# A change to a kernel

A Trainium2 kernel in raw Bass. Each change is traced through the code before it is run; then its result is given, and at the end why.

## The inputs

From the reference program:

~~~python
D_MODEL = 1024
BATCH = 1
SEQ = 256
DEPTH = 2
GROUP_WIDTH = D_MODEL // 2
D_MIX = 3 * GROUP_WIDTH
ATTN_HEADS = 4
ATTN_HEAD_DIM = GROUP_WIDTH // (2 * ATTN_HEADS)
Q_BLOCK = 128
SSD_HEAD_DIM = 64
SSD_HEADS = GROUP_WIDTH // SSD_HEAD_DIM
SSD_GROUPS = 2
SSD_STATE = 128
SSD_CONV = 4
SSD_CHUNK = 128
SSD_XBC = GROUP_WIDTH + 2 * SSD_GROUPS * SSD_STATE
SC_WIDTH = GROUP_WIDTH
SC_CONV = 3
D_FF = 2816
N_EXPERTS = 8
TOP_K = 2
D_FF_EXPERT = 3584
MOE_BLOCK = 256
EPS = 1e-6
QK_WIDTH = ATTN_HEADS * 2 * ATTN_HEAD_DIM
IN_WIDTHS = (QK_WIDTH, QK_WIDTH, ATTN_HEADS * 2 * ATTN_HEAD_DIM,
             GROUP_WIDTH, SSD_XBC, SSD_HEADS,
             SC_WIDTH, SC_WIDTH, SC_WIDTH)
IN_COLS = sum(IN_WIDTHS)
IN_SPLITS = tuple(int(v) for v in np.cumsum(IN_WIDTHS)[:-1])
kernel_name = 'hymba_style_diffattn_ssd_shortconv_moe'
~~~

The reference program's inputs, by name, type and shape:

~~~text
x: float32 [1, 256, 1024]
c: float32 [1, 1024]
w_mod: float32 [2, 1024, 6144]
b_mod: float32 [2, 6144]
norm_mix_pre: float32 [2, 1024]
norm_mix_post: float32 [2, 1024]
norm_ffn_pre: float32 [2, 1024]
norm_ffn_post: float32 [2, 1024]
w_in: float32 [2, 1024, 4616]
w_out: float32 [2, 1536, 1024]
lambda_qk: float32 [2, 4, 64]
attn_subln: float32 [2, 128]
ssd_conv_w: float32 [2, 4, 1024]
ssd_conv_b: float32 [2, 1024]
ssd_dt_bias: float32 [2, 8]
ssd_a_log: float32 [2, 8]
ssd_d: float32 [2, 8]
ssd_norm: float32 [2, 512]
sconv_w: float32 [2, 3, 512]
ffn_w1: float32 [1, 1024, 2816]
ffn_w3: float32 [1, 1024, 2816]
ffn_w2: float32 [1, 2816, 1024]
moe_router: float32 [1, 1024, 8]
moe_w1: float32 [1, 8, 1024, 3584]
moe_w3: float32 [1, 8, 1024, 3584]
moe_w2: float32 [1, 8, 3584, 1024]
~~~

## The kernel

This version passes the check below. Parts that the changes do not touch are left out, as marked.

~~~python
import math
from contextlib import ExitStack
import concourse.bass as bass
from concourse import mybir
ALU = mybir.AluOpType
ACT = mybir.ActivationFunctionType
AX = mybir.AxisListType
F32 = mybir.dt.float32
F32R = mybir.dt.float32r
I32 = mybir.dt.int32
U32 = mybir.dt.uint32
P = 128
EPS = 1e-6
NEG = -1e30
D = 1024
SEQ = 256
DEPTH = 2
GW = D // 2
HEADS = 4
HD = GW // (2 * HEADS)
SH, SP_, SG, SN = 8, 64, 2, 128
XBC = GW + 2 * SG * SN
SCONV, CCONV = 3, 4
FF = 2816
NE = 8
FE = 3584
KT = D // P
TT = SEQ // P
NM = 6 * KT
OFF = dict(q=0, k=GW, v=2 * GW, z=3 * GW, xbc=4 * GW, dt=4 * GW + XBC)
OFF["gb"] = OFF["dt"] + SH
OFF["gc"] = OFF["gb"] + GW
OFF["u"] = OFF["gc"] + GW
SLOT = 2048
RING = 7
STAGES = 3
JSTAGES = 6
LEAD = 3
FCH = 512
NCH = FE // FCH
JOB_SLOTS = NCH * 6
EXTRA = 3
NJOB = NE + EXTRA
NQ = FF // 256
NMOD = NM // 2
FIRST_MOD = 2 * KT // 2
OUTS = [("xbc", 0), ("xbc", 1), ("xbc", 2), ("xbc", 3), ("q", 0), ("q", 1), ("k", 0), ("k", 1),
        ("v", 0), ("v", 1), ("gc", 0), ("gc", 1), ("u", 0), ("u", 1), ("gb", 0), ("gb", 1),
        ("z", 0), ("z", 1)]
NOUT = len(OUTS)
TOKEN_MAJOR = ("v", "z")
WOUT_ORDER = [4, 5, 2, 3, 0, 1]
NU = HEADS * TT
AFTER_OUT = {
    0: [("dt", 0), ("conv", 0)], 1: [("conv", 1)], 2: [("conv", 2)], 3: [("conv", 3), ("cum", 0)],
    5: [("tok", 0)], 7: [("decay", 0)],
    9: [("ssd", 0), ("soft", 0)],
    10: [("decay", 1), ("soft", 1), ("pt", 0)],
    11: [("pv", 0), ("soft", 2), ("pt", 1)],
    12: [("ssd", 1), ("pv", 1), ("soft", 3), ("pt", 2)],
    13: [("pv", 2), ("soft", 4), ("pt", 3)],
    14: [("pv", 3), ("soft", 5), ("pt", 4)],
    15: [("sconv", 0), ("pv", 4), ("soft", 6), ("pt", 5)],
    16: [("pv", 5), ("soft", 7), ("pt", 6)],
    17: [("pv", 6), ("ssdnorm", 0), ("pt", 7)],
}
def schedule():
    s = []
    staged = [DEPTH * (NOUT + len(WOUT_ORDER)) + 3 * NQ]
    def split(l=0):
        if staged[0]:
            staged[0] -= 1
            s.append(("split", l, 0))
    def mods(l, a, b):
        for i in range(a, b):
            s.append(("mod", l, i))
            s.append(("modcol", l, i))
    mods(0, 0, FIRST_MOD)
    s.append(("modfin", 0, 0))
    for _ in range(LEAD):
        split()
    next_mod = 0
    for l in range(DEPTH):
        s.append(("norm", l, 0))
        m = FIRST_MOD if l == 0 else next_mod
        first = m
        for i in range(NOUT):
            s.append(("out", l, i))
            split(l)
            if first < m <= NMOD:
                s.append(("modcol", l, m - 1))
            if m < NMOD:
                s.append(("mod", l, m))
            m += 1
            s.extend((name, l, j) for name, j in AFTER_OUT.get(i, []))
        s.append(("modfin", l, 1))
        for n in range(len(WOUT_ORDER)):
            if n == 1:
                s.append(("pv", l, 7))
                s.append(("ssdT", l, 0))
            if n == 3:
                s.append(("attn", l, 0))
            if n == 4:
                s.append(("grow", l, 0))
            s.append(("wout", l, n))
            split(l)
        s.append(("post", l, 0))
        s.append(("norm", l, 1))
        s.append(("grow", l, 1))
        if l == 0:
            for q in range(NQ + 1):
                if q < NQ:
                    s.append(("up", l, q))
                    split(l)
                    s.append(("gate", l, q))
                    split(l)
                if q:
                    s.append(("down", l, q - 1))
                    split(l)
                if q:
                    mods(1, next_mod, next_mod + 2)
                    next_mod += 2
                    if next_mod == FIRST_MOD:
                        s.append(("modfin", 1, 0))
            s.append(("post", l, 1))
    return s
RMS = ["pre_mix", "ssd", "attn", "post_mix", "pre_ffn", "post_ffn"]
RMS_OF = dict(pre_mix=D, ssd=GW // SG, attn=2 * HD, post_mix=D, pre_ffn=D, post_ffn=D)
def lam_init(layer):
    return 0.8 - 0.6 * math.exp(-0.3 * layer)
def build(nc, x, c, w_mod, b_mod, norm_mix_pre, norm_mix_post, norm_ffn_pre, norm_ffn_post,
          w_in, w_out, lambda_qk, attn_subln, ssd_conv_w, ssd_conv_b, ssd_dt_bias,
          ssd_a_log, ssd_d, ssd_norm, sconv_w, ffn_w1, ffn_w3, ffn_w2,
          moe_router, moe_w1, moe_w3, moe_w2, out):
    def k_rows(w, k0, nk, col, n):
        return w.rearrange("(t p) n -> p t n", p=P)[:, k0:k0 + nk, col:col + n]
    def out_slot(l, i):
        kind, half = OUTS[i]
        if kind in TOKEN_MAJOR:
            return k_rows(w_in[l], half * 4, 4, OFF[kind], 512)
        return k_rows(w_in[l], 0, KT, OFF[kind] + 256 * half, 256)
    SCHED = schedule()
    of_step = {"out": out_slot,
               "wout": lambda l, n: k_rows(w_out[l], 2 * WOUT_ORDER[n], 2, 0, D),
               "up": lambda l, q: k_rows(ffn_w1[0], 0, KT, q * 256, 256),
               "gate": lambda l, q: k_rows(ffn_w3[0], 0, KT, q * 256, 256),
               "down": lambda l, q: k_rows(ffn_w2[0], 2 * q, 2, 0, D)}
    staged_src = [of_step[name](l, i) for name, l, i in SCHED if name in of_step]
    ND = len(staged_src)
    stream = []
    n_mod = n_st = 0
    for name, l, i in SCHED:
        if name == "mod":
            stream.append((True, n_mod, k_rows(w_mod[l], 0, KT, i * 256, 256)))
            n_mod += 1
        elif name == "split":
            stream.append((False, n_st, staged_src[n_st]))
            n_st += 1
    NS = len(stream)
    stream_of = [n for n, (is_mod, _, _) in enumerate(stream) if not is_mod]
    stream_of_mod = [n for n, (is_mod, _, _) in enumerate(stream) if is_mod]
    assert n_st == ND and not any(m for m, _, _ in stream[-RING:])
    JOB = []
    for _ch in range(NCH + 1):
        if _ch < NCH:
            JOB += [("w1", _ch, 0), ("w1", _ch, 1), ("w3", _ch, 0), ("w3", _ch, 1)]
        if _ch:
            JOB += [("w2", _ch - 1, 0), ("w2", _ch - 1, 1)]
    assert len(JOB) == JOB_SLOTS and JOB_SLOTS % RING == 0 and JOB_SLOTS % JSTAGES == 0
    w1_v = moe_w1[0].rearrange("e (t p) n -> e p t n", p=P)
    w3_v = moe_w3[0].rearrange("e (t p) n -> e p t n", p=P)
    w2_v = moe_w2[0].rearrange("e (t p) n -> e p t n", p=P)
    def job_source(e, kind, ch, half):
        if kind == "w2":
            return w2_v[bass.ds(e, 1), :, ch * 4 + half * 2:ch * 4 + half * 2 + 2, :].rearrange("e p t n -> (e p) t n")
        v = w1_v if kind == "w1" else w3_v
        return v[bass.ds(e, 1), :, half * 4:half * 4 + 4, ch * FCH:(ch + 1) * FCH].rearrange("e p t n -> (e p) t n")
    with ExitStack() as ctx:
        def sb(name, shape, dt=F32, stack=ctx):
            return stack.enter_context(nc.sbuf_tensor(name, shape, dt))
        def sem(name):
            return ctx.enter_context(nc.semaphore(name))
        with ExitStack() as loading:
            ring = sb("weight_ring", [P, RING, SLOT], F32, loading)
        ring_lo = sb("lo_ring", [P, RING, SLOT], F32R)
        st_hi = [sb(f"stage_hi{i}", [P, SLOT], F32R) for i in range(STAGES)]
        x_tok = sb("x_tok", [P, TT, D])
        xn = sb("xn", [P, TT, D])
        h_hi = sb("h_hi", [P, KT, SEQ], F32R)
        h_lo = sb("h_lo", [P, KT, SEQ], F32R)
        qk = sb("qk", [P, KT, SEQ])
        praw = sb("praw", [P, 3, P])
        pcol = sb("pcol", [P, 3 * P])
        gate_row = sb("gate_row", [P, D])
        modc = sb("modc", [P, DEPTH, NM])
        acol = sb("acol", [P, DEPTH, 2, KT])
        gcol = sb("gcol", [P, DEPTH, 2, KT])
        subc = sb("subc", [P, DEPTH])
        macc = sb("macc", [P, 2, 256])
        c_act = sb("c_act", [P, KT])
        ident = sb("ident", [P, P])
        ones = sb("ones", [P, P])
        upper = sb("upper", [P, P])
        strict = sb("strict", [P, P])
        maskT = sb("maskT", [P, P])
        maskq = sb("maskq", [P, 2, P])
        iota = sb("iota", [P, P])
        neghalf = sb("neghalf", [P, 8])
        small = sb("small", [P, 3, DEPTH * SH])
        lamq = sb("lamq", [P, DEPTH, 4, HD])
        lamp = sb("lamp", [P, DEPTH, 2, HD])
        lams = sb("lams", [P, DEPTH, 2])
        lame = sb("lame", [P, DEPTH, 2])
        nlam = sb("nlam", [P, DEPTH])
        aexp = sb("aexp", [P, DEPTH * SH])
        wdt = sb("wdt", [P, DEPTH, KT, SH])
        wrt = sb("wrt", [P, KT, NE])
        sumsq = sb("sumsq", [P, DEPTH * len(RMS), 8])
        msq = sb("msq", [P, DEPTH * len(RMS), 8])
        rstd = sb("rstd", [P, DEPTH * len(RMS), 8])
        lix = sb("lix", [P, TT, NE], U32)
        ejob = sb("ejob", [P, NJOB], I32)
# ... lines 223 to 226 left out
        PADX = CCONV - 1
        PADU = SCONV - 1
# ... lines 229 to 272 left out
        a_hi = m("a_hi", [P, 4, P], F32R)
        a_lo = m("a_lo", [P, 4, P], F32R)
        y_e = m("y_e", [P, D])
        sel = m("sel", [P, TT, P], F32R)
        selg = m("selg", [P, TT, P])
        selgT = m("selgT", [P, TT, P])
        lg, lmx, oh1, oh2, msk, gts = (m(n, [P, TT, NE]) for n in ("lg", "lmx", "oh1", "oh2", "msk", "gts"))
        lixf = m("lixf", [P, TT, 2])
        ldel, led, lden, lg1, lg2 = (m(n, [P, TT]) for n in ("ldel", "led", "lden", "lg1", "lg2"))
        posj, mskj, gtsj = (m(n, [P, TT, NJOB + 1]) for n in ("posj", "mskj", "gtsj"))
        cnts, over, ranki, rank = (m(n, [P, NE]) for n in ("cnts", "over", "ranki", "rank"))
        ohk = m("ohk", [P, EXTRA, NE])
        pick = m("pick", [P, TT, EXTRA, NE])
        epick = m("epick", [P, EXTRA, NE])
        ejobf = m("ejobf", [P, NJOB])
        njf = m("njf", [P, 1])
        ht_hi = h_hi[:].rearrange("p k s -> p (k s)").rearrange("p (t d) -> p t d", t=TT)
        ht_lo = h_lo[:].rearrange("p k s -> p (k s)").rearrange("p (t d) -> p t d", t=TT)
        ps = ctx.enter_context(nc.psum_tensor("ps", [P, 8, 512], F32))
        def pair(b):
            return ps[:, b:b + 2, :].rearrange("p b n -> p (b n)")
        def mod_bank(l, i):
            return 3 if l and i < FIRST_MOD else 2
        SSDB = 3
        DTC, ACC, ALC, CBC = 0, 16, 32, 256
        UPB, GATEB, TPB, YB = 0, 1, 2, 4
        FREE = [3, 6, 7, 3]
        landed = [sem(f"weights_landed{i}") for i in range(RING)]
        hi_ready = sem("hi_ready")
        lo_ready = sem("lo_ready")
        st_used = sem("st_used")
        macc_ready = sem("macc_ready")
        mcol_done = sem("mcol_done")
        x_landed = sem("x_landed")
        par_landed = sem("par_landed")
        consts = sem("consts")
        zeroed = sem("zeroed")
        parT = sem("parT")
        pars = sem("pars")
        c_ready = sem("c_ready")
        lam_s = sem("lam_s")
        lam_e = sem("lam_e")
        mod_ready = sem("mod_ready")
        grow_done = sem("grow_done")
        grow_ready = sem("grow_ready")
        ss_ready = sem("ss_ready")
        rstd_ready = sem("rstd_ready")
        xn_ready = sem("xn_ready")
        xnT_ready = sem("xnT_ready")
        hT_ready = sem("hT_ready")
        hh_ready = sem("hh_ready")
        hl_ready = sem("hl_ready")
        proj_done = sem("proj_done")
# ... lines 326 to 398 left out
        def rq(l, name):
            return l * len(RMS) + RMS.index(name)
        def col(tile, row):
            return pcol[:, tile * P + row:tile * P + row + 1]
        def cols(tile, row, n):
            return pcol[:, tile * P + row:tile * P + row + n]
        ROW_BMOD = 8
        GAIN = {"pre_mix": 0, "post_mix": 16, "pre_ffn": 32, "post_ffn": 48}
        ROW_CW = 64
        ROW_CB, ROW_SW, ROW_SN, ROW_AS = 0, 16, 40, 48
        DT_BIAS, A_LOG, D_SKIP = range(3)
        NOUT_Z = OUTS.index(("z", 1)) + 1
        NOUT_V = OUTS.index(("v", 1)) + 1
        NOUT_GB = OUTS.index(("gb", 1)) + 1
        @block.sync
        def _(sp):
            sp.dma_start(x_tok[:], x.rearrange("b (t p) d -> p (b t) d", p=P)).then_inc(x_landed, 16)
            for n, (_, _, src) in enumerate(stream):
                if n >= RING:
                    was_mod, i, _ = stream[n - RING]
                    sp.wait_ge(macc_ready if was_mod else st_used, i + 1)
                sp.dma_start(ring[:, n % RING, :].rearrange("p (a b) -> p a b", a=src.shape[1]),
                             src).then_inc(landed[n % RING], 16)
            def load_expert(job, e):
                for i, (kind, ch, half) in enumerate(JOB):
                    s = (NS + i) % RING
                    sp.wait_ge(st_used, job * JOB_SLOTS + (ND + i - RING + 1))
                    src = job_source(e, kind, ch, half)
                    sp.dma_start(ring[:, s, :].rearrange("p (a b) -> p a b", a=src.shape[1]),
                                 src).then_inc(landed[s], 16)
# ... lines 429 to 438 left out
            sp.wait_ge(stored, 16)
        @block.gpsimd
        def _(pool):
            nc.gpsimd.memset(ones[:], 1.0)
            nc.gpsimd.memset(neghalf[:], -0.5)
            nc.gpsimd.memset(maskq[:], 0.0)
            nc.gpsimd.memset(maskT[:], 0.0)
            nc.gpsimd.memset(ident[:], 0.0)
            nc.gpsimd.drain()
            nc.gpsimd.affine_select(out=ident[:], in_=ident[:], compare_op=ALU.not_equal, fill=1.0,
                                    base=0, pattern=[[-1, P]], channel_multiplier=1)
            nc.gpsimd.affine_select(out=upper[:], in_=ones[:], compare_op=ALU.is_ge, fill=0.0,
                                    base=0, pattern=[[1, P]], channel_multiplier=-1)
            nc.gpsimd.affine_select(out=strict[:], in_=ones[:], compare_op=ALU.is_gt, fill=0.0,
                                    base=0, pattern=[[1, P]], channel_multiplier=-1)
            nc.gpsimd.affine_select(out=maskT[:], in_=maskT[:], compare_op=ALU.is_ge, fill=NEG,
                                    base=0, pattern=[[1, P]], channel_multiplier=-1)
            nc.gpsimd.affine_select(out=maskq[:, 1, :], in_=maskq[:, 1, :], compare_op=ALU.is_ge, fill=NEG,
                                    base=0, pattern=[[-1, P]], channel_multiplier=1)
            nc.gpsimd.iota(iota[:], pattern=[[1, P]], base=0, channel_multiplier=0,
                           allow_small_or_imprecise_dtypes=True)
            nc.gpsimd.drain().then_inc(consts, 1)
            def serve_rms(l, name, n):
                r = rq(l, name)
                pool.wait_ge(ss_ready, r + 1)
                nc.gpsimd.tensor_scalar(msq[:, r, 0:n], sumsq[:, r, 0:n], 1.0 / RMS_OF[name], EPS, ALU.mult, ALU.add)
                nc.gpsimd.drain()
                nc.gpsimd.tensor_tensor(rstd[:, r, 0:n], msq[:, r, 0:n], neghalf[:, 0:n],
                                        ALU.pow).then_inc(rstd_ready, 1)
            for name, l, i in SCHED:
                if name == "norm":
                    serve_rms(l, ("pre_mix", "pre_ffn")[i], TT)
                elif name == "ssdnorm":
                    serve_rms(l, "ssd", TT * SG)
                elif name == "attn":
                    serve_rms(l, "attn", TT * HEADS)
                elif name == "post":
                    serve_rms(l, ("post_mix", "post_ffn")[i], TT)
                elif name == "sconv":
                    pool.wait_ge(proj_out, NOUT * l + NOUT_GB)
                    nc.gpsimd.memset(uT[:, :, 0:PADU], 0.0)
                    nc.gpsimd.tensor_tensor(uT[:, :, PADU:], uT[:, :, PADU:], gcT[:], ALU.mult)
                    nc.gpsimd.drain()
                    for j in range(4):
                        nc.gpsimd.tensor_scalar(gcT[:, j, :], uT[:, j, 0:SEQ],
                                                col(2, ROW_SW + 12 * l + j), None, ALU.mult)
                    for k in range(1, SCONV):
                        for j in range(4):
                            nc.gpsimd.tensor_scalar(s_tap, uT[:, j, k:k + SEQ],
                                                    col(2, ROW_SW + 12 * l + 4 * k + j), None, ALU.mult)
                            nc.gpsimd.drain()
                            nc.gpsimd.tensor_tensor(gcT[:, j, :], gcT[:, j, :], s_tap, ALU.add)
                            nc.gpsimd.drain()
                    nc.gpsimd.tensor_tensor(gbT[:], gcT[:], gbT[:], ALU.mult)
                    nc.gpsimd.drain().then_inc(sconv_ready, 1)
            serve_rms(DEPTH - 1, "post_ffn", TT)
        @block.scalar
        def _(act):
# ... lines 497 to 514 left out
            for l in range(DEPTH):
                act.dma_start(wdt[:, l], k_rows(w_in[l], 0, KT, OFF["dt"], SH)).then_inc(par_landed, 16)
            act.dma_start(wrt[:], k_rows(moe_router[0], 0, KT, 0, NE)).then_inc(par_landed, 16)
            act.wait_ge(pars, 1)
            nc.scalar.activation(c_act[:], cols(0, 0, KT), ACT.Silu).then_inc(c_ready, 1)
            nc.scalar.activation(aexp[:], small[:, A_LOG, :], ACT.Exp)
            act.wait_ge(lam_s, 1)
            nc.scalar.activation(lame[:], lams[:], ACT.Exp).then_inc(lam_e, 1)
            def squares(l, name, parts, scratch):
                r = rq(l, name)
                for i, a in enumerate(parts):
                    if i and i % len(scratch) == 0:
                        nc.scalar.drain()
                    nc.scalar.activation(scratch[i % len(scratch)], a, ACT.Square, accum_out=sumsq[:, r, i:i + 1])
                nc.scalar.drain().then_inc(ss_ready, 1)
            xn_scratch = [xn[:, t, :] for t in range(TT)]
            def copy_projection(l, i):
                kind, half = OUTS[i]
                if kind in TOKEN_MAJOR and not half:
                    return
                act.wait_ge(proj_done, NOUT * l + i + 1)
                if kind == "v":
# ... lines 537 to 546 left out
            for name, l, i in SCHED:
                if name == "split":
                    n, k = stream_of[n_split], n_split
                    act.wait_ge(landed[n % RING], 16 * (n // RING + 1))
                    if k >= STAGES:
                        act.wait_ge(st_used, k - STAGES + 1)
                    nc.scalar.copy(st_hi[k % STAGES][:], ring[:, n % RING, :]).then_inc(hi_ready, 1)
                    n_split += 1
                elif name == "norm":
# ... lines 556 to 648 left out
            nc.scalar.activation(led[:], ldel[:], ACT.Exp).then_inc(r_exp, 1)
            nc.scalar.mul(selgT[:], maskq[:, 0:1, :].to_broadcast([P, TT, P]), 0.0).then_inc(sgt_ready, 1)
            def gathered_hi(job):
                for g in range(2):
                    act.wait_ge(gat_done, job * 4 + (g + 1))
                    nc.scalar.copy(xe_hi[:, 4 * g:4 * g + 4, :],
                                   ps[:, FREE[g], :].rearrange("p (k n) -> p k n", k=4)).then_inc(xh_ready, 1)
# ... lines 656 to 659 left out
            with act.Fori(0, n_jobs) as job:
                def split(i):
                    n = NS + i
                    act.wait_ge(landed[n % RING], job * (16 * JOB_SLOTS // RING) + 16 * (n // RING + 1))
                    act.wait_ge(st_used, job * JOB_SLOTS + (ND + i - JSTAGES + 1))
                    nc.scalar.copy(jst_hi[i % JSTAGES][:], ring[:, n % RING, :]).then_inc(hi_ready, 1)
                def silu(ch):
                    act.wait_ge(m_up, job * NCH + (ch + 1))
                    if ch:
                        act.wait_ge(m_ac, job * NCH + ch)
                    nc.scalar.activation(m_silu[:], ps[:, UPB, :], ACT.Silu).then_inc(m_sl, 1)
                def transposed(ch):
                    act.wait_ge(m_tp, job * NCH + (ch + 1))
                    nc.scalar.copy(a_hi[:], ps[:, TPB, :].rearrange("p (k n) -> p k n", k=4)).then_inc(m_th, 1)
# ... lines 674 to 701 left out
        def _(dve):
# ... lines 703 to 715 left out
            nc.vector.drain()
            dve.wait_ge(c_ready, 1)
            def per_head(a):
                return a.unsqueeze(2).to_broadcast([P, SH, SP_])
            def heads(a):
                return a.rearrange("p (h n) -> p h n", h=SH)
            def raw(a):
                return a.bitcast(F32)
            def norm(l, s):
                n = 2 * l + s
                r = rq(l, ("pre_mix", "pre_ffn")[s])
# ... lines 727 to 730 left out
                for g in range(5):
                    if g < 4:
                        dve.wait_ge(xnT_ready, 4 * n + g + 1)
                        for j in range(2):
                            kt = 2 * g + j
                            nc.vector.tensor_scalar(hT[:, kt, :], ps[:, 4 + g % 2, j * SEQ:(j + 1) * SEQ],
                                                    acol[:, l, s, kt:kt + 1], modc[:, l, 3 * KT * s + kt:3 * KT * s + kt + 1],
                                                    ALU.mult, ALU.add)
                        nc.vector.drain().then_inc(hT_ready, 1)
# ... lines 740 to 743 left out
            def post_norm(l, s, name, parts):
                r = rq(l, name)
                dve.wait_ge(rstd_ready, r + 1)
                dve.wait_ge(grow_ready, 2 * l + s + 1)
                for t in range(TT):
                    nc.vector.scalar_tensor_tensor(out=xn[:, t, :], in0=parts[t], scalar=rstd[:, r, t:t + 1],
                                                   in1=gate_row[:], op0=ALU.mult, op1=ALU.mult)
                nc.vector.drain()
                nc.vector.tensor_tensor(x_tok[:], x_tok[:], xn[:], ALU.add)
                nc.vector.drain().then_inc(x_ready, 1)
            n_split = n_macc = 0
            for name, l, i in SCHED:
                if name == "split":
                    n, k = stream_of[n_split], n_split
                    dve.wait_ge(hi_ready, k + 1)
                    if k >= STAGES:
                        dve.wait_ge(st_used, k - STAGES + 1)
                    nc.vector.tensor_tensor(ring_lo[:, n % RING, :], ring[:, n % RING, :], raw(st_hi[k % STAGES][:]),
                                            ALU.subtract).then_inc(lo_ready, 1)
                    n_split += 1
                elif name == "mod":
                    n = stream_of_mod[n_macc]
                    dve.wait_ge(landed[n % RING], 16 * (n // RING + 1))
                    if n_macc >= 2:
                        dve.wait_ge(mcol_done, n_macc - 1)
                    w = ring[:, n % RING, :].rearrange("p (k n) -> p k n", k=KT)
                    acc = macc[:, n_macc % 2, :]
                    for k in range(KT):
                        if k:
                            nc.vector.drain()
                            nc.vector.scalar_tensor_tensor(out=acc, in0=w[:, k, :], scalar=c_act[:, k:k + 1], in1=acc,
                                                           op0=ALU.mult, op1=ALU.add)
                        else:
                            nc.vector.tensor_scalar(acc, w[:, k, :], c_act[:, k:k + 1], None, ALU.mult)
                    nc.vector.drain().then_inc(macc_ready, 1)
                    n_macc += 1
                elif name == "modfin":
                    a, b = (0, 2 * KT) if i == 0 else (2 * KT, NM)
                    dve.wait_ge(mcol_done, NMOD * l + b // 2)
                    nc.vector.tensor_tensor(modc[:, l, a:b], ps[:, mod_bank(l, a // 2), a:b],
                                            cols(0, ROW_BMOD + NM * l + a, b - a), ALU.add)
                    nc.vector.drain()
                    for s, (pre, post) in enumerate((("pre_mix", "post_mix"), ("pre_ffn", "post_ffn"))):
                        o = 3 * KT * s
                        if s == i:
                            nc.vector.scalar_tensor_tensor(out=acol[:, l, s], in0=modc[:, l, o + KT:o + 2 * KT], scalar=1.0,
                                                           in1=cols(1, GAIN[pre] + KT * l, KT), op0=ALU.add, op1=ALU.mult)
                        if i:
                            nc.vector.tensor_tensor(gcol[:, l, s], modc[:, l, o + 2 * KT:o + 3 * KT],
                                                    cols(1, GAIN[post] + KT * l, KT), ALU.mult)
                    nc.vector.drain().then_inc(mod_ready, 1)
                elif name == "norm":
                    norm(l, i)
                elif name == "conv":
                    dve.wait_ge(proj_out, NOUT * l + i + 1)
                    if i == 0:
                        nc.vector.memset(xbcT[:, :, 0:PADX], 0.0)
                        nc.vector.drain()
                    if 4 * l + i > 0:
                        dve.wait_ge(conv_done, 4 * l + i)
                    for k in range(CCONV):
                        for j in range(2):
                            ct = 2 * i + j
                            w = col(1, ROW_CW + 8 * CCONV * l + 8 * k + ct)
                            if k == 0:
                                nc.vector.tensor_scalar(cacc[:, j, :], xbcT[:, ct, 0:SEQ], w,
                                                        col(2, ROW_CB + 8 * l + ct), ALU.mult, ALU.add)
                            else:
                                nc.vector.scalar_tensor_tensor(out=cacc[:, j, :], in0=xbcT[:, ct, k:k + SEQ], scalar=w,
                                                               in1=cacc[:, j, :], op0=ALU.mult, op1=ALU.add)
                        last = nc.vector.drain()
                    last.then_inc(conv_acc, 1)
                elif name == "dt":
                    dve.wait_ge(dt_mm, l + 1)
                    bias = small[:, DT_BIAS, SH * l:SH * (l + 1)].unsqueeze(1).to_broadcast([P, TT, SH])
                    nc.vector.tensor_tensor(dtr[:], ps[:, SSDB, DTC:DTC + TT * SH].rearrange("p (t h) -> p t h", t=TT),
                                            bias, ALU.add)
# ... lines 821 to 843 left out
                    nc.vector.drain()
                    an = aexp[:, SH * l:SH * (l + 1)].unsqueeze(1).to_broadcast([P, TT, SH])
                    nc.vector.scalar_tensor_tensor(out=dA[:], in0=dtr[:], scalar=-1.0, in1=an, op0=ALU.mult, op1=ALU.mult)
                    nc.vector.drain().then_inc(dt_ready, 1)
# ... lines 848 to 1036 left out
            def select(job, table_job):
                for t in range(TT):
                    one = lambda a: a[:, t, bass.ds(table_job, 1)]
                    nc.vector.tensor_scalar(sel[:, t, :], iota[:], one(posj), one(mskj), ALU.is_equal, ALU.mult)
                    nc.vector.tensor_scalar(selg[:, t, :], iota[:], one(posj), one(gtsj), ALU.is_equal, ALU.mult)
                nc.vector.drain().then_inc(sel_ready, 1)
            def gathered_lo(job):
                for g in range(2):
                    dve.wait_ge(gat_done, job * 4 + (g + 3))
                    nc.vector.tensor_copy(xe_lo[:, 4 * g:4 * g + 4, :],
                                          ps[:, FREE[2 + g], :].rearrange("p (k n) -> p k n", k=4)).then_inc(xl_ready, 1)
            def scattered(job):
                for g in range(4):
                    t, half = g // 2, g % 2
                    dve.wait_ge(sca_done, job * 4 + (g + 1))
                    y = y_moe[:, t, half * 512:(half + 1) * 512]
                    nc.vector.tensor_tensor(y, y, ps[:, FREE[g], :], ALU.add).then_inc(sca_out, 1)
            select(0, 0)
            gathered_lo(0)
            with dve.Fori(0, n_jobs) as job:
                def split(i):
                    n = NS + i
                    dve.wait_ge(hi_ready, job * JOB_SLOTS + (ND + i + 1))
                    nc.vector.tensor_tensor(ring_lo[:, n % RING, :], ring[:, n % RING, :], raw(jst_hi[i % JSTAGES][:]),
                                            ALU.subtract).then_inc(lo_ready, 1)
                def product(ch):
                    dve.wait_ge(m_sl, job * NCH + (ch + 1))
                    dve.wait_ge(m_gt, job * NCH + (ch + 1))
                    nc.vector.tensor_tensor(m_act[:, ch % 2, :], m_silu[:], ps[:, GATEB, :], ALU.mult).then_inc(m_ac, 1)
                def transposed(ch):
                    dve.wait_ge(m_th, job * NCH + (ch + 1))
                    nc.vector.tensor_tensor(a_lo[:], ps[:, TPB, :].rearrange("p (k n) -> p k n", k=4), raw(a_hi[:]),
                                            ALU.subtract).then_inc(m_tl, 1)
                for i in range(4):
                    split(i)
                for ch in range(1, NCH + 1):
                    o = 4 if ch == 1 else 6 * ch - 2
                    split(o)
                    product(ch - 1)
# ... lines 1076 to 1078 left out
                    if ch < NCH:
# ... lines 1080 to 1086 left out
                        split(o + 5)
                    else:
                        transposed(ch - 1)
                        gathered_lo(job + 1)
# ... lines 1091 to 1094 left out
        def _(pe):
            used = [0]
            def weights(l, name, i):
                k = used[0]
                used[0] += 1
                pe.wait_ge(lo_ready, k + 1)
                a = staged_src[k].shape[1]
                return [s.rearrange("p (a b) -> p a b", a=a)
                        for s in (st_hi[k % STAGES][:], ring_lo[:, stream_of[k] % RING, :])]
            mm = nc.tensor.matmul
            def product(dst, left, right, start, stop):
                (lh, ll), (rh, rl) = left, right
                mm(dst, lh, rh, start=start, stop=False)
                mm(dst, lh, rl, start=False, stop=False)
                return mm(dst, ll, rh, start=False, stop=stop)
            pe.wait_ge(par_landed, 18 * 16)
            pe.wait_ge(consts, 1)
            pe.wait_ge(zeroed, 1)
            for i in range(3):
                last = nc.tensor.transpose(ps[:, 7, i * P:(i + 1) * P], praw[:, i, :], ident[:])
            last.then_inc(parT, 1)
            def mix_parts(tile, t):
                s = slice(t * P, (t + 1) * P)
                if tile >= 8:
                    return sc_hi[:, tile - 8, s], sc_lo[:, tile - 8, s]
                return h_hi[:, tile, s], h_lo[:, tile, s]
            n_mcol = 0
            for name, l, i in SCHED:
                if name == "modcol":
                    b = mod_bank(l, i)
                    if i == 0 and l:
                        pe.wait_ge(x_ready, 2 * l - 1)
                    if i == FIRST_MOD:
                        pe.wait_ge(mod_ready, 2 * l + 1)
                    pe.wait_ge(macc_ready, n_mcol + 1)
                    for j in range(2):
                        last = mm(ps[:, b, 2 * i + j:2 * i + j + 1], macc[:, n_mcol % 2, j * P:(j + 1) * P], ones[:, 0:1],
                                  start=True, stop=True)
                    last.then_inc(mcol_done, 1)
                    n_mcol += 1
                elif name == "norm":
                    n = 2 * l + i
                    pe.wait_ge(xn_ready, n + 1)
                    for g in range(4):
                        if g >= 2:
                            pe.wait_ge(hT_ready, 4 * n + g - 1)
                        for j in range(2):
                            for t in range(TT):
                                kt = 2 * g + j
                                last = nc.tensor.transpose(ps[:, 4 + g % 2, j * SEQ + t * P:j * SEQ + (t + 1) * P],
                                                           xn[:, t, kt * P:(kt + 1) * P], ident[:])
                        last.then_inc(xnT_ready, 1)
                    pe.wait_ge(hl_ready, 4 * n + 4)
                elif name == "out":
                    kind, half = OUTS[i]
                    n = NOUT * l + i
                    if kind in TOKEN_MAJOR:
                        if half == 0 and n:
                            pe.wait_ge(proj_out, n)
                        wh, wl = weights(l, name, i)
                        for t in range(TT):
                            for k in range(4):
                                kt = 4 * half + k
                                s = slice(t * P, (t + 1) * P)
                                last = product(ps[:, t, :], (h_hi[:, kt, s], h_lo[:, kt, s]), (wh[:, k, :], wl[:, k, :]),
                                               kt == 0, kt == KT - 1)
                        last.then_inc(st_used, 1)
                        if half:
                            nc.tensor.drain().then_inc(proj_done, 2)
                    else:
                        if n >= 2:
                            pe.wait_ge(proj_out, n - 1)
# ... lines 1167 to 1174 left out
                elif name == "dt":
                    for t in range(TT):
                        for k in range(KT):
                            last = mm(ps[:, SSDB, DTC + SH * t:DTC + SH * (t + 1)], hT[:, k, t * P:(t + 1) * P], wdt[:, l, k, :],
                                      start=(k == 0), stop=(k == KT - 1))
                    last.then_inc(dt_mm, 1)
                elif name == "cum":
                    pe.wait_ge(dt_ready, l + 1)
                    for t in range(TT):
                        mm(ps[:, SSDB, ACC + SH * t:ACC + SH * (t + 1)], upper[:], dA[:, t, :], start=True, stop=True)
                    mm(ps[:, SSDB, ALC:ALC + SH], ones[:], dA[:, 0, :], start=True, stop=True).then_inc(cum_done, 1)
                elif name == "tok":
                    pe.wait_ge(conv_done, 4 * l + 4)
# ... lines 1188 to 1194 left out
                elif name == "decay":
                    if i == 0:
                        pe.wait_ge(tok_act, l + 1)
                    else:
                        pe.wait_ge(y_out, 2 * l + 1)
                        pe.wait_ge(state_ready, l + 1)
                    for h in range(SH):
                        mm(pair(4)[:, h * P:(h + 1) * P], dA[:, i, h:h + 1].to_broadcast([P, P]), upper[:],
                           start=True, stop=True)
                    for g in range(SG):
# ... lines 1205 to 1260 left out
                elif name == "grow":
                    if i == 0:
                        pe.wait_ge(mod_ready, 2 * l + 2)
                        pe.wait_ge(mixf_ready, 2 * l + 1)
                    else:
# ... lines 1266 to 1270 left out
                elif name == "wout":
                    r = WOUT_ORDER[i]
                    if i == 0:
                        pe.wait_ge(proj_out, NOUT * (l + 1))
                        pe.wait_ge(mod_ready, 2 * l + 2)
                        pe.wait_ge(mt_ready, 2 * l + 2)
                    if i % 2 == 0:
# ... lines 1278 to 1288 left out
                elif name in ("up", "gate"):
# ... lines 1290 to 1292 left out
                    if i:
                        pe.wait_ge(f_ac if b else f_sl, i)
                    wh, wl = weights(l, name, i)
                    for j in range(2):
# ... lines 1297 to 1300 left out
                    last.then_inc(st_used, 1)
                    nc.tensor.drain().then_inc(f_gt if b else f_up, 1)
                elif name == "down":
                    wh, wl = weights(l, name, i)
# ... lines 1305 to 1320 left out
            for g in range(4):
# ... lines 1322 to 1327 left out
                if g == 1:
# ... lines 1329 to 1332 left out
                    mm(ps[:, 6, 32:40], ones[:], msk[:, 0, :], start=True, stop=False)
                    mm(ps[:, 6, 32:40], ones[:], msk[:, 1, :], start=False, stop=True).then_inc(pos_done, 1)
            pe.wait_ge(htok_l, 4)
            for half in range(2):
                last = mm(ps[:, YB + half, :], maskq[:, 0, :], y_moe[:, 0, 0:512], start=True, stop=True)
            last.then_inc(m_dn, 1)
            def gather(job):
                pe.wait_ge(sel_ready, job + 1)
                for g in range(4):
                    if g == 3:
                        pe.wait_ge(xh_ready, job * 2 + 1)
                    src = (ht_hi, ht_lo)[g // 2]
                    for k in range(4):
                        kt = 4 * (g % 2) + k
                        for t in range(TT):
                            last = mm(ps[:, FREE[g], k * P:(k + 1) * P], src[:, t, kt * P:(kt + 1) * P], sel[:, t, :],
                                      start=(t == 0), stop=(t == TT - 1))
                    last.then_inc(gat_done, 1)
            def scatter(job):
                pe.wait_ge(ye_out, job + 1)
                pe.wait_ge(sgt_ready, job + 1)
                for g in range(4):
                    t, half = g // 2, g % 2
                    if g == 3:
                        pe.wait_ge(sca_out, job * 4 + 1)
                    mm(ps[:, FREE[g], :], selgT[:, t, :], y_e[:, half * 512:(half + 1) * 512],
                       start=True, stop=True).then_inc(sca_done, 1)
            pe.wait_ge(routed, 1)
            n_jobs = pe.value_load(njob[0:1, 0:1], min_val=NE, max_val=NJOB)
            gather(0)
            with pe.Fori(0, n_jobs) as job:
                slot = [0]
                def job_weights(kind):
                    i = slot[0]
                    assert JOB[i][0] == kind
                    pe.wait_ge(lo_ready, job * JOB_SLOTS + (ND + i + 1))
                    slot[0] += 1
                    a = 2 if kind == "w2" else 4
                    return [s.rearrange("p (a b) -> p a b", a=a)
                            for s in (jst_hi[i % JSTAGES][:], ring_lo[:, (NS + i) % RING, :])]
                def transpose(ch):
                    pe.wait_ge(m_ac, job * NCH + (ch + 1))
                    for k in range(4):
                        last = nc.tensor.transpose(ps[:, TPB, k * P:(k + 1) * P], m_act[:, ch % 2, k * P:(k + 1) * P], ident[:])
                    last.then_inc(m_tp, 1)
                pe.wait_ge(xh_ready, job * 2 + 2)
                pe.wait_ge(xl_ready, job * 2 + 2)
                for ch in range(NCH + 1):
                    if ch < NCH:
                        for b, kind in ((UPB, "w1"), (GATEB, "w3")):
                            if ch:
                                pe.wait_ge(m_sl if b == UPB else m_ac, job * NCH + ch)
                            for kh in range(2):
                                wh, wl = job_weights(kind)
# ... lines 1387 to 1390 left out
                                last.then_inc(st_used, 1)
                            nc.tensor.drain().then_inc(m_up if b == UPB else m_gt, 1)
                            if ch and b == UPB:
                                transpose(ch - 1)
# ... lines 1395 to 1421 left out
_INS = ["x", "c", "w_mod", "b_mod", "norm_mix_pre", "norm_mix_post", "norm_ffn_pre", "norm_ffn_post",
# ... lines 1423 to 1425 left out
_OUTS = [((1, SEQ, D), "float32")]
def kernel(**inputs):
# ... lines 1428 to 1433 left out
    for name in _INS:
        a = _np.ascontiguousarray(inputs[name])
        arrays[f"in_{name}_dram"] = a
        args.append(nc.dram_tensor(f"in_{name}_dram", a.shape, _mybir.dt.from_np(a.dtype), kind="ExternalInput").ap())
    for i, (shape, dtype) in enumerate(_OUTS):
        dt = _mybir.dt.from_np(_np.dtype(dtype))
        args.append(nc.dram_tensor(f"out_{i}_dram", shape, dt, kind="ExternalOutput").ap())
# ... lines 1441 to 1444 left out
~~~

## The check

Each version is built for the chip and then run in the instruction-level simulator with its race detector on. The run must end, and the outputs must be finite and agree with the reference within bounds. A version can fail by a data race, a semaphore race, a deadlock, NaN or inf, wrong values, a read of memory that it has not written, or a refusal by the build. The simulator fills memory that was never written with NaN and refuses most reads of bytes that still belong to an earlier tile. The race detector takes semaphore waits and drains, with what follows from them, as order. Queue order serves between TensorE's matmuls and transposes, except in the row-tile case below; on another engine it does not order a compute instruction's write after an earlier compute instruction's read, whatever the distance. It also counts as data races, when nothing orders them, two engines on one PSUM bank and 32-partition quadrant, reads included; two matmuls from different row tiles of one tiling mode into one bank and quadrant; and two Pool instructions in which different Q7 cores both read or both write the same 16 partitions, the cores being counted from each operand's start partition. A wait on an engine's compute instruction covers its earlier compute instructions. Most reads of SBUF or PSUM bytes last written under another tensor's name are refused, padding included.

## Change 1, to the kernel above

~~~diff
--- before.py
+++ after.py
@@ -32,7 +32,7 @@
 OFF["gc"] = OFF["gb"] + GW
 OFF["u"] = OFF["gc"] + GW
 SLOT = 2048
-RING = 7
+RING = 6
 STAGES = 3
 JSTAGES = 6
 LEAD = 3
@@ -75,25 +75,29 @@
         for i in range(a, b):
             s.append(("mod", l, i))
             s.append(("modcol", l, i))
+    waiting = []
+    def finish_pmod():
+        while waiting:
+            s.append(("modcol",) + waiting.pop(0))
+    def pmod(l, i):
+        finish_pmod()
+        s.append(("pmod", l, i))
+        waiting.append((l, i))
     mods(0, 0, FIRST_MOD)
     s.append(("modfin", 0, 0))
     for _ in range(LEAD):
         split()
-    next_mod = 0
     for l in range(DEPTH):
         s.append(("norm", l, 0))
-        m = FIRST_MOD if l == 0 else next_mod
-        first = m
         for i in range(NOUT):
             s.append(("out", l, i))
             split(l)
-            if first < m <= NMOD:
-                s.append(("modcol", l, m - 1))
-            if m < NMOD:
-                s.append(("mod", l, m))
-            m += 1
+            if l == 0 and FIRST_MOD + i < NMOD:
+                pmod(l, FIRST_MOD + i)
             s.extend((name, l, j) for name, j in AFTER_OUT.get(i, []))
-        s.append(("modfin", l, 1))
+        if l == 0:
+            finish_pmod()
+            s.append(("modfin", 0, 1))
         for n in range(len(WOUT_ORDER)):
             if n == 1:
                 s.append(("pv", l, 7))
@@ -112,16 +116,18 @@
                 if q < NQ:
                     s.append(("up", l, q))
                     split(l)
+                    pmod(1, 2 * q)
                     s.append(("gate", l, q))
                     split(l)
+                    pmod(1, 2 * q + 1)
                 if q:
                     s.append(("down", l, q - 1))
                     split(l)
-                if q:
-                    mods(1, next_mod, next_mod + 2)
-                    next_mod += 2
-                    if next_mod == FIRST_MOD:
-                        s.append(("modfin", 1, 0))
+            pmod(1, NMOD - 2)
+            pmod(1, NMOD - 1)
+            finish_pmod()
+            s.append(("modfin", 1, 0))
+            s.append(("modfin", 1, 1))
             s.append(("post", l, 1))
     return s
 RMS = ["pre_mix", "ssd", "attn", "post_mix", "pre_ffn", "post_ffn"]
@@ -196,6 +202,7 @@
         acol = sb("acol", [P, DEPTH, 2, KT])
         gcol = sb("gcol", [P, DEPTH, 2, KT])
         subc = sb("subc", [P, DEPTH])
+        pm = sb("pool_mod", [P, 2, KT // 2, 256])
         macc = sb("macc", [P, 2, 256])
         c_act = sb("c_act", [P, KT])
         ident = sb("ident", [P, P])
@@ -291,6 +298,8 @@
         ps = ctx.enter_context(nc.psum_tensor("ps", [P, 8, 512], F32))
         def pair(b):
             return ps[:, b:b + 2, :].rearrange("p b n -> p (b n)")
+        def mod_units(n):
+            return n if n <= FIRST_MOD else 2 * n - FIRST_MOD
         def mod_bank(l, i):
             return 3 if l and i < FIRST_MOD else 2
         SSDB = 3
@@ -301,6 +310,8 @@
         hi_ready = sem("hi_ready")
         lo_ready = sem("lo_ready")
         st_used = sem("st_used")
+        pm_landed = [sem(f"pool_mod_landed{i}") for i in range(2)]
+        pacc_ready = sem("pacc_ready")
         macc_ready = sem("macc_ready")
         mcol_done = sem("mcol_done")
         x_landed = sem("x_landed")
@@ -465,8 +476,33 @@
                 nc.gpsimd.drain()
                 nc.gpsimd.tensor_tensor(rstd[:, r, 0:n], msq[:, r, 0:n], neghalf[:, 0:n],
                                         ALU.pow).then_inc(rstd_ready, 1)
+            halves = [(l, i, half) for name, l, i in SCHED if name == "pmod" for half in range(2)]
+            def load_half(n):
+                if n < len(halves):
+                    l, i, half = halves[n]
+                    pool.dma_start(pm[:, n % 2], k_rows(w_mod[l], half * KT // 2, KT // 2, i * 256, 256)
+                                   ).then_inc(pm_landed[n % 2], 16)
+            load_half(0)
+            load_half(1)
+            pool.wait_ge(c_ready, 1)
+            n_half = 0
             for name, l, i in SCHED:
-                if name == "norm":
+                if name == "pmod":
+                    for half in range(2):
+                        n = n_half
+                        w = pm[:, n % 2]
+                        pool.wait_ge(pm_landed[n % 2], 16 * (n // 2 + 1))
+                        cb = c_act[:, half * 4:half * 4 + 4].unsqueeze(2).to_broadcast([P, KT // 2, 256])
+                        nc.gpsimd.tensor_tensor(w, w, cb, ALU.mult)
+                        nc.gpsimd.drain()
+                        nc.gpsimd.tensor_tensor(w[:, 0:2, :], w[:, 0:2, :], w[:, 2:4, :], ALU.add)
+                        nc.gpsimd.drain()
+                        pool.wait_ge(mcol_done, FIRST_MOD + n - 1)
+                        nc.gpsimd.tensor_tensor(macc[:, (FIRST_MOD + n) % 2, :], w[:, 0, :], w[:, 1, :], ALU.add)
+                        nc.gpsimd.drain().then_inc(pacc_ready, 1)
+                        load_half(n + 2)
+                        n_half += 1
+                elif name == "norm":
                     serve_rms(l, ("pre_mix", "pre_ffn")[i], TT)
                 elif name == "ssdnorm":
                     serve_rms(l, "ssd", TT * SG)
@@ -779,10 +815,14 @@
                     n_macc += 1
                 elif name == "modfin":
                     a, b = (0, 2 * KT) if i == 0 else (2 * KT, NM)
-                    dve.wait_ge(mcol_done, NMOD * l + b // 2)
-                    nc.vector.tensor_tensor(modc[:, l, a:b], ps[:, mod_bank(l, a // 2), a:b],
+                    dve.wait_ge(mcol_done, mod_units(NMOD * l + b // 2))
+                    bank = ps[:, mod_bank(l, a // 2), :]
+                    nc.vector.tensor_tensor(modc[:, l, a:b], bank[:, a:b],
                                             cols(0, ROW_BMOD + NM * l + a, b - a), ALU.add)
                     nc.vector.drain()
+                    if l or i:
+                        nc.vector.tensor_tensor(modc[:, l, a:b], modc[:, l, a:b], bank[:, NM + a:NM + b], ALU.add)
+                        nc.vector.drain()
                     for s, (pre, post) in enumerate((("pre_mix", "post_mix"), ("pre_ffn", "post_ffn"))):
                         o = 3 * KT * s
                         if s == i:
@@ -1126,12 +1166,17 @@
                         pe.wait_ge(x_ready, 2 * l - 1)
                     if i == FIRST_MOD:
                         pe.wait_ge(mod_ready, 2 * l + 1)
-                    pe.wait_ge(macc_ready, n_mcol + 1)
-                    for j in range(2):
-                        last = mm(ps[:, b, 2 * i + j:2 * i + j + 1], macc[:, n_mcol % 2, j * P:(j + 1) * P], ones[:, 0:1],
-                                  start=True, stop=True)
-                    last.then_inc(mcol_done, 1)
-                    n_mcol += 1
+                    units = mod_units(NMOD * l + i + 1) - mod_units(NMOD * l + i)
+                    for u in range(units):
+                        if units == 1:
+                            pe.wait_ge(macc_ready, n_mcol + 1)
+                        else:
+                            pe.wait_ge(pacc_ready, n_mcol - FIRST_MOD + 1)
+                        for j in range(2):
+                            last = mm(ps[:, b, u * NM + 2 * i + j:u * NM + 2 * i + j + 1],
+                                      macc[:, n_mcol % 2, j * P:(j + 1) * P], ones[:, 0:1], start=True, stop=True)
+                        last.then_inc(mcol_done, 1)
+                        n_mcol += 1
                 elif name == "norm":
                     n = 2 * l + i
                     pe.wait_ge(xn_ready, n + 1)
~~~

### Trace

1. The diff in order.
- `RING` goes from 7 to 6. It touches `ring`, `ring_lo`, `landed`, and every slot index.
- `schedule()` has new `pmod` entries. The `modcol` of each `pmod` is queued in `waiting` until the next `pmod` or `finish_pmod`. `modfin(1,0)` and `modfin(1,1)` both move to just before `post(0,1)`.
- `pm` is added, [P, 2, 4, 256] F32.
- `mod_units` maps mod indices to units. New semaphores are `pm_landed[2]` and `pacc_ready`.
- Pool loads half weights into `pm`, scales and folds them, and writes `macc`.
- DVE `modfin` waits on unit counts and adds a second column group at `NM + a`.
- PE `modcol` runs one or two units, at columns `u * NM + 2i + j` of bank 2 or 3.

2. Space and ring. `ring` and `ring_lo` lose one slot of 2048 × 4 = 8192 bytes. They are at one address, because the `loading` stack closes before `ring_lo` is made. `pm` adds 2 × 4 × 256 × 4 = 8192 bytes, so the sum is unchanged. `JOB_SLOTS` = 42 divides by 6. `stream` has 8 mods followed by 81 splits, so NS = 89, ND = 81, and the last six entries hold no mod. In the expert loop, each semaphore gains 16 × 42 / 6 = 112 per job, which equals `job * (16 * JOB_SLOTS // RING)`. The DMA for slot i waits for `st_used` ND+i-5, and ACT waits for the same value through `JSTAGES` = 6. The smaller ring therefore adds no new limit there, and this closes.

3. Ring reuse in the stream. For n = 6, `stream[0]` is a mod, so SP waits for `macc_ready` 1. For n = 14, `stream[8]` is split 0, so SP waits for `st_used` 1. Splits run three ahead of use (`LEAD` = 3), inside six slots. This closes.

4. Unit counts. `mod_units(8)` = 8, `mod_units(9)` = 10, `mod_units(24)` = 40, `mod_units(48)` = 88. Layer 0 queues mods 8 to 23, which is 16. Layer 1 queues 0 to 21 in the q loop, then 22 and 23, which is 24. Together 40 mods make 80 halves, and 8 + 80 = 88. PE's wait `pacc_ready >= n_mcol - 8 + 1` matches half numbers. The counts agree.

5. Is `macc` safe between Pool and PE? Half n writes slot (8+n)%2 after `mcol_done >= 7 + n`. The slot's previous unit is 6+n, complete at count 7+n. For n = 0 this is unit 6, written by DVE, then read by PE after `macc_ready`. For n = 2 it is unit 8, read by PE after `pacc_ready` 1. Both hazards close on `pool.wait_ge(mcol_done, FIRST_MOD + n - 1)`.

6. Is `pm` safe? `load_half(n + 2)` follows `nc.gpsimd.drain()`, so Pool's reads of that slot have ended. One load per semaphore is outstanding, with waits 16, 16, 32, 32, and so on. This respects the warning in the Trainium skill, "DMA: Bandwidth & Descriptors", that two DMAs sharing a semaphore can fill each other's counts. The in-place Pool operations are separated by drains, all operands start at partition 0, and all are in SBUF. `c_act` is covered by `pool.wait_ge(c_ready, 1)`, and `consts` is signalled earlier on Pool, so no cycle with `pars` shows.

7. PSUM. The added columns end at 95, inside the bank's 512. Every matmul there uses `start=True, stop=True`, so nothing accumulates across calls. `modfin(0,1)` waits for 40, when all layer 0 columns are done. Its second read must be ordered before PE's next bank 2 write, which a PE wait for `mod_ready` does; the printed guard is `if i == FIRST_MOD: pe.wait_ge(mod_ready, 2 * l + 1)`. Bank 3 writes for layer 1 start after `x_ready` 1. Some users of these banks are in omitted lines, so they cannot be listed.

8. Layer 0 progress. After `out 0`, Pool gets `pmod(0,8)`: half 0 waits for 7, half 1 for 8. After `out 1`, PE runs `modcol(0,8)`, which waits for `mod_ready` 1. `modfin(0,0)` precedes it in the schedule and needs only 8 units. `pmod(0,23)` comes before `sconv` on Pool, and `modcol(0,23)` comes after `out 17`. `modfin(0,1)` follows that. Layer 0 advances, with `mod_ready` = 2.

9. Does layer 1 advance past `modcol(1,8)`? That guard gives `mod_ready >= 3` for l = 1. The third increment is `modfin(1,0)`. The old schedule issued it as soon as `next_mod == FIRST_MOD`, before mod 8. The new one appends it after `pmod(1, NMOD - 1)` and `finish_pmod()`, that is, after the whole q loop. PE meets `modcol(1,8)` when `pmod(1,9)` is queued, at q = 4 after `gate 4`.

10. Can DVE run ahead to that `modfin`? By then PE has used 24 layer 0 mixer slabs, `up 0..4` (5), `gate 0..4` (5), and `down 0..2` (3): `st_used` = 37. Splits issued are 3 + 24 + 5 + 5 + 3 = 40, numbers 0 to 39. The next split, after `down 3`, is k = 40, and DVE waits with `dve.wait_ge(st_used, k - STAGES + 1)`, which is 38. Only `down 3` on PE can supply the 38th, and it is behind the blocked `modcol`. ACT waits for the same 38.

11. A second closure of the cycle. Even if DVE reached it, `modfin(1,0)` waits for `mod_units(32)` = 56. Units 40 to 55 are mods 0 to 7, so this wait alone could be met; the block is DVE's position in program order. `modfin(1,0)` is the only printed source of the third increment, and the old passing waits 2l+1 and 2l+2 fit two increments per layer. No hidden extra increment fits them. Pool stops too: its halves wait for `mcol_done`, which stays at 56.

12. Weighing. Ring size, `pm`, `macc` and the unit arithmetic close. The deferred `modfin(1,0)` leaves PE waiting for a DVE step that is behind splits only PE can release. The cycle holds on every schedule. No earlier race appears in printed lines. The forecast is a deadlock in the layer 0 feed-forward, at `modcol(1,8)`.

Verdict before the run: it deadlocks (chance of passing: 3 in 100).

### Result

The version deadlocked.

~~~text
DeadlockException: Deadlock detected!
simulate(): machine quiescent with 7 timeline(s) still parked — deadlock:
  Core 0: DVE waits for ACT, ACT waits for PE, PE waits for DVE.
  The program has branches, so an instruction said to be still to come may never run.
  Core 0: DVE is stuck at I-3408 (EventSemaphore, just before kernel.py:797): hi_ready (Sem106) is 40 and must be >= 41. ACT I-2045 (TensorCopy, kernel.py:589) would add 1, but ACT is stuck at it; 82 more instructions would add to it.
  Core 0: ACT is stuck at I-2045 (TensorCopy, kernel.py:589): st_used (Sem108) is 37 and must be >= 38. PE I-6371 (Matmult, kernel.py:1149) would add 1, but comes 29 instructions after I-6340, where PE is stuck; 85 more instructions would add to it.
  Core 0: PE is stuck at I-6340 (EventSemaphore, just before kernel.py:1176): mod_ready (Sem123) is 2 and must be >= 3. DVE I-3515 (Drain, just before kernel.py:820) would add 1, but comes 69 instructions after I-3408, where DVE is stuck; 1 more instruction would add to it.
  Core 0: SP is stuck at I-150 (DMACopy, kernel.py:431): st_used (Sem108) is 37 and must be >= 38. PE I-6371 (Matmult, kernel.py:1149) would add 1, but comes 29 instructions after I-6340, where PE is stuck; 85 more instructions would add to it.
  Core 0: PL is stuck at I-1359 (TensorTensor, kernel.py:501): mcol_done (Sem113) is 56 and must be >= 57. PE I-6342 (Matmult, kernel.py:1176) would add 1, but comes 2 instructions after I-6340, where PE is stuck; 31 more instructions would add to it.
~~~

## Trying a fix

Steps 9 and 10 found this fault: PE is stuck at `modcol(1,8)` with `mod_ready` 2 against 3, and ACT and SP with `st_used` 37 against 38. Bank 2 was last read by `modfin(0,1)`, the second increment, as far as the printed lines show, so the guard likely needs only `l + 1`; the deferred `modfin(1,0)` can then stay.

~~~diff
--- before.py
+++ after.py
@@ -1166,5 +1166,5 @@
                         pe.wait_ge(x_ready, 2 * l - 1)
                     if i == FIRST_MOD:
-                        pe.wait_ge(mod_ready, 2 * l + 1)
+                        pe.wait_ge(mod_ready, l + 1)
                     units = mod_units(NMOD * l + i + 1) - mod_units(NMOD * l + i)
                     for u in range(units):
~~~

Layer 0 still waits for 1; layer 1 waits for 2, which PE already awaited in `grow` and `wout`. PE can then reach `down 3`. `modfin(1,0)` reads bank 3 and needs 56 units, `modfin(1,1)` reads bank 2 and needs 88. The new risk is bank 3, whose columns must survive all of the feed-forward; its columns survived several uniform q iterations before. A hidden race around the left-out `grow` lines remains possible, but success is more likely. Chance of passing: 85 in 100.

The patched version passed the check.

The run confirms that waiting for `l + 1` removes the cycle and that no second fault shows; the patched version was not run on a chip. The patch cures the fault and keeps the whole change, the late `modfin(1,0)` included. "Bank 2 was last read by `modfin(0,1)`" holds for printed lines only; the left-out ones were guessed at. Issuing `modfin(1,0)` before mod 8 is another place to mend, untried.

## Why change 1 failed

The deciding rule comes from the code and the message: a wait cannot depend on work that stands behind it, on its own engine or through the waits of others. Here PE at `modcol(1,8)` waits for DVE's `modfin(1,0)`, which stands behind split 40, and split 40 needs the `st_used` increment of `down 3`, which stands behind that `modcol` on PE. Before the change, `modfin(1,0)` directly followed `modcol(1,7)` and stood ahead of mod 8, so the same guard was always met. A chip would likely hang as well (not run), since the Trainium skill's "Debugging Trainium Hangs" names unsatisfiable semaphore waits as a cause.

The trace in hindsight. The forecast was right. Steps 9 and 10 decided it, and the counts 37, 40, 38 and 56 recount correctly.

Step 10 picks the wrong wait for DVE in "DVE waits with `dve.wait_ge(st_used, k - STAGES + 1)`". Its first wait for split 40 is `dve.wait_ge(hi_ready, k + 1)`, 41, and it is stuck there; the `st_used` wait holds ACT.

Step 7 names only the `FIRST_MOD` line as "the printed guard" for bank 2 after `modfin(0,1)`. It misses the printed `grow` and `wout` waits for `mod_ready` 2 in layer 0, which already order that read. That read needs the count 2 and not 3, so the patch may lower the guard at layer 1.

Step 11's heading "A second closure of the cycle" is wrong by its own text, since count 56 meets that wait.

The result settles step 11's doubt about another increment. Step 7's doubt about omitted users of the banks rested on unseen lines; the check of the patched version reports no conflict there.

To carry over. When a producer step such as a `modfin` is moved later in a schedule shared by several engines, list every wait whose count needs that step's increment, and check that none stands ahead, in its engine's program order, of work that the producer's engine needs before it reaches the step. Then ask, bank by bank, whether the old guard still protects anything.
